# A change to a kernel

A Trainium2 kernel in Tile for eight cores. Each change is traced through the code before it is run; then its result is given, and at the end why.

## The inputs

From the reference program:

~~~python
D_MODEL = 1024
BATCH = 1
SEQ = 1024
DEPTH = 1
CONV_WIDTH = D_MODEL // 2
CONV_K = 3
N_HEADS = 4
HEAD_DIM = D_MODEL // 16
V_DIM = 2 * HEAD_DIM
ATTN_WIDTH = N_HEADS * V_DIM
N_BRANCH = 2
D_FF = 4 * D_MODEL
Q_BLOCK = 128
EPS = 1e-6
IN_WIDTH = 3 * CONV_WIDTH + 3 * ATTN_WIDTH + N_BRANCH * D_MODEL
kernel_name = "hybrid_shortconv_diffattn_alibi_encoder"
_drawn_inputs = setup_float32
def setup_float32(seed: int = 0) -> dict:
    key = jax.random.key(0)
    ks = jax.random.split(key, 12)
    f32 = jnp.float32
    n = lambda k, shp: jax.random.normal(k, shp, dtype=f32)
    return {
        "x": n(ks[0], (BATCH, SEQ, D_MODEL)),
        "w_in": n(ks[1], (DEPTH, D_MODEL, IN_WIDTH)) * D_MODEL ** -0.5,
        "b_gate": 0.01 * n(ks[2], (DEPTH, N_BRANCH, D_MODEL)),
        "conv_w": n(ks[3], (DEPTH, CONV_K, CONV_WIDTH)) * CONV_K ** -0.5,
        "w_conv_out": n(ks[4], (DEPTH, CONV_WIDTH, D_MODEL)) * CONV_WIDTH ** -0.5,
        "lambda_qk": 0.1 * n(ks[5], (DEPTH, 4, HEAD_DIM)),
        "subln_g": 1.0 + 0.02 * n(ks[6], (DEPTH, V_DIM)),
        "w_attn_out": n(ks[7], (DEPTH, ATTN_WIDTH, D_MODEL)) * ATTN_WIDTH ** -0.5,
        "w_o": n(ks[8], (DEPTH, D_MODEL, D_MODEL)) * D_MODEL ** -0.5,
        "norm_g": 1.0 + 0.02 * n(ks[9], (DEPTH, 4, D_MODEL)),
        "w_ff1": n(ks[10], (DEPTH, D_MODEL, D_FF)) * D_MODEL ** -0.5,
        "w_ff2": n(ks[11], (DEPTH, D_FF, D_MODEL)) * D_FF ** -0.5,
    }
def setup_float32(seed=0):
    import zlib
    import numpy as np
    out = dict(_drawn_inputs(seed))
    spreads = {}
    factors = {'b_gate': 8.0, 'subln_g': 5.575}
    for name, (base, spread) in spreads.items():
        noise = np.random.default_rng([zlib.crc32(name.encode()), seed]).standard_normal(out[name].shape)
        drawn = base * np.exp(spread * noise) if base else spread * noise
        out[name] = __import__('jax').numpy.asarray(drawn.astype(out[name].dtype))
    for name, factor in factors.items():
        out[name] = (out[name] * factor).astype(out[name].dtype)
    return out
def setup_inputs():
    return {k: jnp.asarray(v).astype(jnp.bfloat16) for k, v in setup_float32(0).items()}
~~~

## The kernel

This version passes the check below.

~~~python
import numpy as np
import ml_dtypes
import concourse.bass as bass
from concourse import mybir
from concourse.replica_groups import (
    CoreAddress,
    get_dma_mask_from_physical,
    logical_to_physical_core_id,
)
BF = mybir.dt.bfloat16
F32 = mybir.dt.float32
AF = mybir.ActivationFunctionType
ALU = mybir.AluOpType
AX = mybir.AxisListType
DEPTH = 4
GROUPS = [list(range(8))]
NH = 4
EPS = 1e-6
def input_shard_spec():
    return {}
def _tables():
    bf = ml_dtypes.bfloat16
    ident = np.eye(128, dtype=np.float32).astype(bf)
    qaug = np.zeros((33, 1024), np.float32)
    kaug = np.zeros((NH, 33, 1024), np.float32)
    kaug[:, 32, :] = 1.0
    dd = np.zeros((NH, 128, 128), np.float32)
    a = np.arange(128, dtype=np.float32)
    for r in range(8):
        sl = slice(r * 128, (r + 1) * 128)
        qaug[3 * r, sl] = 1.0
        qaug[3 * r + 1, sl] = 1.0
        qaug[3 * r + 2, sl] = a
    for h in range(NH):
        s = 2.0 ** (-8.0 * (h + 1) / NH)
        dd[h] = -s * np.abs(a[:, None] - a[None, :])
        for r in range(8):
            for kb in range(8):
                if r == kb:
                    continue
                sg = 1.0 if r > kb else -1.0
                sl = slice(kb * 128, (kb + 1) * 128)
                kaug[h, 3 * r, sl] = sg * s * a
                kaug[h, 3 * r + 1, sl] = sg * s * 128.0 * (kb - r)
                kaug[h, 3 * r + 2, sl] = -sg * s
    return ident, qaug.astype(bf), kaug.astype(bf), dd.astype(bf)
def kernel(tc, ins, outs):
    nc = tc.nc
    x, out = ins["x"][0], outs[0][0]
    w_in, b_gate, conv_w = ins["w_in"][0], ins["b_gate"][0], ins["conv_w"][0]
    w_co, lqk, subg = ins["w_conv_out"][0], ins["lambda_qk"][0], ins["subln_g"]
    w_ao, w_o, ng = ins["w_attn_out"][0], ins["w_o"][0], ins["norm_g"][0]
    w1, w2 = ins["w_ff1"][0], ins["w_ff2"][0]
    ident_np, qaug_np, kaug_np, dd_np = _tables()
    ident_d = nc.inline_tensor(ident_np, name="identtab")
    qaug_d = nc.inline_tensor(qaug_np, name="qaugtab")
    kaug_d = nc.inline_tensor(kaug_np.reshape(NH * 33, 1024), name="kaugtab")
    q_ = np.arange(128)
    pair_d = nc.inline_tensor((q_[:, None] % 64 == q_[None, :] % 64).astype(np.float32), name="pairtab")
    dd_d = nc.inline_tensor(dd_np.reshape(NH * 128, 128), name="ddtab")
    V, S, G, T, Y = nc.vector, nc.scalar, nc.gpsimd, nc.tensor, nc.sync
    ET = mybir.EngineType
    from contextlib import ExitStack
    with ExitStack() as st:
        cst = st.enter_context(tc.sbuf_pool(name="cst", bufs=1))
        big = st.enter_context(tc.sbuf_pool(name="big", bufs=1))
        wts = st.enter_context(tc.sbuf_pool(name="wts", bufs=1))
        act = st.enter_context(tc.sbuf_pool(name="act", bufs=1))
        wk = st.enter_context(tc.sbuf_pool(name="wk", bufs=2))
        pmm = st.enter_context(tc.psum_pool(name="pmm", bufs=5))
        ptr = st.enter_context(tc.psum_pool(name="ptr", bufs=3))
        def mmt(name="mm"):
            return pmm.tile([128, 512], F32, name=name, tag="mm")
        def trt(name="tr"):
            return ptr.tile([128, 1024], BF, name=name, tag="tr")
        def act_t(name="ac"):
            return ptr.tile([128, 512], F32, name=name, tag="tr")
        zr = act.tile([128, 4, 128], BF, name="zr")
        gr = [act.tile([128, 8, 128], BF, name=f"gr{n}") for n in range(2)]
        orv = act.tile([128, 8, 128], BF, name="orv")
        uT = [big.tile([128, 4, 8, 128], BF, name=f"uT{h}", tag=f"b{2 + h}") for h in range(2)]
        ccm = tc.collective(
            replica_groups=GROUPS, shared_outs=[zr[:], gr[0][:], gr[1][:], orv[:], uT[1][:]], sems=5)
        cc = ccm.__enter__()
        st.enter_context(tc.manual_schedule(engines={ET.PE, ET.SP, ET.Activation, ET.DVE, ET.Pool}))
        xr = big.tile([128, 4, 1024], BF, name="xr", tag="b0")
        xown = big.tile([128, 1024], BF, name="xown", tag="b1")
        uown = act.tile([128, 8, 128], BF, name="uown", tag="t4")
        def load_x(i):
            if i < 4:
                Y.dma_start(out=xr[:, i, :], in_=x[i * 128:(i + 1) * 128, :])
            else:
                Y.dma_start(out=xown[:], in_=x[bass.ds((pid & 3) * 128 + 512, 128), :])
        load_x(0)
        pid = Y.partition_id()
        head = pid // 2
        win = wts.tile([128, 8, 704], BF, name="win", tag="win")
        w_in_v = w_in.rearrange("(t p) c -> p t c", p=128)
        bases = {0: 1536, 64: 2048, 256: 512, 320: 0, 384: 1024}
        def load_w(c0):
            Y.dma_start(out=win[:, :, c0:c0 + 64], in_=w_in_v[:, :, bass.ds(pid * 64 + bases[c0], 64)])
        def load_wg(n):
            Y.dma_start(out=win[:, :, 448 + n * 128:576 + n * 128],
                        in_=w_in_v[:, :, bass.ds(pid * 128 + 3072 + n * 1024, 128)])
        g0 = cst.tile([128, 8], BF, name="g0")
        ident = cst.tile([128, 128], BF, name="ident")
        S.dma_start(out=ident[:], in_=ident_d[:, :])
        g0r = cst.tile([8, 128], BF, name="g0r")
        S.dma_start(out=g0r[:], in_=ng[0, :].rearrange("(t p) -> t p", p=128))
        load_x(4)
        load_w(0)
        load_w(64)
        load_x(1)
        load_x(2)
        load_x(3)
        Y.dma_start(out=win[:, :, 128:256], in_=w_in_v[:, :, bass.ds(head * 128 + 2560, 128)])
        kT = act.tile([128, 1024], BF, name="kT", tag="t2")
        qT = act.tile([128, 1024], BF, name="qT", tag="t1")
        Y.dma_start(out=qT[64:97, :], in_=qaug_d[:, :])
        Y.dma_start(out=kT[64:97, :], in_=kaug_d[bass.ds(head * 33, 33), :])
        ddt = cst.tile([128, 128], BF, name="ddt")
        Y.dma_start(out=ddt[:], in_=dd_d[bass.ds(head * 128, 128), :])
        load_wg(0)
        load_w(320)
        load_w(384)
        load_w(256)
        bgb = cst.tile([128, 2], BF, name="bgb")
        Y.dma_start(out=bgb[:], in_=b_gate[:, bass.ds(pid * 128, 128)].rearrange("n p -> p n"))
        cwb = cst.tile([128, 3], BF, name="cwb")
        for hf in range(2):
            Y.dma_start(out=cwb[hf * 64:(hf + 1) * 64, :],
                        in_=conv_w[:, bass.ds(pid * 64, 64)].rearrange("n p -> p n"))
        load_wg(1)
        lqb = cst.tile([128, 4, 64], BF, name="lqb")
        sgb = cst.tile([128, 1], BF, name="sgb")
        Y.dma_start(out=lqb[:].rearrange("p a b -> p (a b)"),
                    in_=lqk.flatten().unsqueeze(0).broadcast_to([128, 256]))
        Y.dma_start(out=sgb[:], in_=subg.rearrange("o p -> p o"))
        xo = act.tile([128, 1024], BF, name="xo")
        pairt = cst.tile([128, 128], F32, name="pairt")
        gb3 = cst.tile([128, 512], BF, name="gb3")
        gb = [cst.tile([128, 1024], BF, name=f"gb{gi}") for gi in (1, 2)]
        wco = wts.tile([128, 4, 1024], BF, name="wco")
        wao = wts.tile([128, 4, 1024], BF, name="wao")
        wo = wts.tile([128, 8, 1024], BF, name="wo", tag="wo")
        w1t = [wts.tile([128, 8, 512], BF, name=f"w1_{c}", tag=f"w1_{c}") for c in range(8)]
        wcov = w_co.rearrange("(r t q) c -> t r q c", t=4, q=16)
        waov = w_ao.rearrange("(t p) c -> p t c", p=128)
        wov = w_o.rearrange("(t p) c -> p t c", p=128)
        w1v = w1.rearrange("(t p) c -> p t c", p=128)
        w2v = w2.rearrange("(t p) c -> p t c", p=128)
        flight = []
        def paced(o, i):
            d = Y.dma_start(out=o, in_=i)
            if len(flight) >= DEPTH:
                tc.add_manual_dep(d.ins, flight[-DEPTH].ins.name,
                                  mybir.DependencyInfo(mybir.DependencyClass.Sync,
                                                       mybir.DependencyReason.DATA), reason="pace")
            flight.append(d)
        half = cst.tile([128, 1], F32, name="half")
        V.memset(half[:], -0.5)
        inner = act.tile([128, 514], BF, name="inner", tag="t9")
        hcs = act.tile([128, 512], BF, name="hcs")
        V.memset(hcs[:], 0.0)
        warm0 = mmt("warm0")
        for t in range(11):
            T.matmul(warm0[:], hcs[:, 0:128], hcs[:], start=True, stop=True)
        V.memset(inner[0:64, 0:1], 0.0)
        V.memset(inner[64:128, 513:514], 0.0)
        vt = act.tile([128, 8, 130], BF, name="vt", tag="t7")
        V.memset(vt[:, :, 128:130], 1.0)
        def rstd_of(ms_, n, name):
            r = wk.tile([128, n], F32, name=name, tag="rstr", bufs=4)
            t = wk.tile([128, n], F32, name=name + "t", tag="rst")
            G.tensor_scalar(t[:], ms_, EPS, None, ALU.add)
            G.tensor_tensor(r[:], t[:], half[:].broadcast_to([128, n]), ALU.pow)
            return r
        g0f = cst.tile([128, 8], F32, name="g0f")
        def fold(c0, n, ks=range(8)):
            for kt in ks:
                V.tensor_scalar(win[:, kt, c0:c0 + n], win[:, kt, c0:c0 + n], g0f[:, kt:kt + 1], None, ALU.mult)
        sqj = act.tile([128, 1024], BF, name="sqj")
        def x_tile(i):
            return xr[:, i, :] if i < 4 else xown[:]
        def x_stat(i):
            ssq = wk.tile([128, 1], F32, name="ssq", tag="ssq", bufs=4)
            S.activation(sqj[:], x_tile(i), AF.Square, scale=1.0 / 32, accum_out=ssq[:])
            return rstd_of(ssq[:], 1, "rx")
        def x_scale(i, r):
            V.tensor_scalar(x_tile(i), x_tile(i), r[:], None, ALU.mult)
        def x_tr(i):
            xt = x_tile(i)
            p = trt()
            for kt in range(8):
                T.transpose(p[:, kt * 128:(kt + 1) * 128], xt[:, kt * 128:(kt + 1) * 128], ident[:])
            dst = uT[0][:, i] if i < 4 else uown[:]
            V.tensor_copy(dst.rearrange("p k r -> p (k r)"), p[:])
        def proj_mm(p, c0, hf, ts=slice(0, 4), ks=range(8)):
            for kt in ks:
                T.matmul(p[:, ts.start * 128:ts.stop * 128].rearrange("p (j r) -> p j r", r=128),
                         win[:, kt, c0:c0 + 128], uT[hf][:, ts, kt, :], start=(kt == 0), stop=(kt == 7))
        def qk_evac(p, hf):
            sl = slice(hf * 512, (hf + 1) * 512)
            S.activation(qT[0:64, sl], p[0:64, :], AF.Copy, scale=0.125)
            V.tensor_copy(kT[0:64, sl], p[64:128, :])
        def v_mm(p, i):
            hf, t = divmod(i, 4)
            for kt in range(8):
                m = T.matmul(p[:, t * 128:(t + 1) * 128], uT[hf][:, t, kt, :],
                             win[:, kt, 128:256], start=(kt == 0), stop=(kt == 7))
            return m
        def v_evac(p, hf):
            S.activation(vt[:, hf * 4:(hf + 1) * 4, 0:128], p[:].rearrange("p (t c) -> p t c", t=4), AF.Copy)
        def conv_mm(p, c0, ks=range(8)):
            for kt in ks:
                for hf in range(2):
                    T.matmul(p[hf * 64:(hf + 1) * 64, :].rearrange("p (j r) -> p j r", r=128),
                             win[:, kt, c0:c0 + 64], uT[hf][:, :, kt, :],
                             start=(kt == 0), stop=(kt == 7))
        gT = [act.tile([128, 8, 128], BF, name=f"gT{n}") for n in range(2)]
        bgs = cst.tile([128, 2], F32, name="bgs")
        def gate_evac(p, n, hf):
            S.activation(gT[n][:, hf * 4:(hf + 1) * 4, :].rearrange("p a b -> p (a b)"), p[:],
                         AF.Tanh, scale=0.5, bias=bgs[:, n:n + 1])
        def gate_mm(p, n, hf, ks=range(8)):
            return proj_mm(p, 448 + n * 128, hf, ks=ks)
        pq = [mmt(f"pq{hf}") for hf in range(2)]
        pv_ = [mmt(f"pv{hf}") for hf in range(2)]
        rs = {}
        def fold_pool(c0, n, ks=slice(0, 8)):
            m = ks.stop - ks.start
            G.tensor_tensor(win[:, ks, c0:c0 + n], win[:, ks, c0:c0 + n],
                            g0[:, ks].unsqueeze(2).broadcast_to([128, m, n]), ALU.mult)
        def member(arm, r):
            return logical_to_physical_core_id(arm.logical - arm.logical % 8 + r, arm.node_id_4)
        order = [0, 4, 1, 2, 3]
        for i in order[:4]:
            rs[i] = x_stat(i)
        x_scale(0, rs[0])
        pg0 = trt("g0t")
        T.transpose(pg0[:, 0:8], g0r[:], ident[0:8, 0:8])
        x_scale(4, rs[4])
        x_tr(0)
        x_tr(4)
        for arm in tc.SwitchCoreId([ET.Pool], n=128):
            me = arm.logical % 8
            peers = [me // 4 * 4 + j for j in range(4)]
            total = 0
            for r in peers:
                peer = member(arm, r)
                to = CoreAddress.from_physical(peer)
                cc.remote_dma(uT[1][:, me % 4], uown[:], remote_sem=cc.sems[4], pid=to.pnc, routing_id=to.rid,
                              dma_engine_mask=get_dma_mask_from_physical(arm.pa.phys, peer))
                total += bin(get_dma_mask_from_physical(peer, arm.pa.phys)).count("1")
            cc.wait_inc(cc.sems[4], total, acquire=[uT[1][:]])
        V.tensor_copy(g0[:], pg0[:, 0:8])
        V.tensor_copy(g0f[:], g0[:])
        fold(0, 128)
        proj_mm(pq[0], 0, 0, slice(0, 1))
        x_scale(1, rs[1])
        x_tr(1)
        rs[3] = x_stat(3)
        x_scale(2, rs[2])
        proj_mm(pq[0], 0, 0, slice(1, 2))
        x_tr(2)
        fold(128, 128)
        v_mm(pv_[0], 0)
        proj_mm(pq[0], 0, 0, slice(2, 3))
        x_scale(3, rs[3])
        x_tr(3)
        v_mm(pv_[0], 1)
        v_mm(pv_[0], 2)
        proj_mm(pq[0], 0, 0, slice(3, 4))
        v_mm(pv_[0], 3)
        qk_evac(pq[0], 0)
        v_evac(pv_[0], 0)
        fold_pool(448, 128)
        V.tensor_scalar(bgs[:], bgb[:], 0.5, None, ALU.mult)
        pg = mmt("pg")
        gate_mm(pg, 0, 0)
        gate_evac(pg, 0, 0)
        proj_mm(pq[1], 0, 1)
        qk_evac(pq[1], 1)
        for i in range(4, 8):
            v_mm(pv_[1], i)
        v_evac(pv_[1], 1)
        fold_pool(320, 128)
        fold_pool(256, 64)
        fold_pool(576, 128)
        cws = cst.tile([128, 3], F32, name="cws")
        V.tensor_copy(cws[:], cwb[:])
        w2t = [None] * 8
        def load_w2(c):
            if c < 6:
                t = big.tile([128, 4, 1024], BF, name=f"w2_{c}", tag=f"b{c}")
            else:
                t = wts.tile([128, 4, 1024], BF, name=f"w2_{c}", tag=f"w1_{c - 6}")
            w2t[c] = t
            for k in range(4):
                paced(t[:, k, :], w2v[:, c * 4 + k, :])
        pT = [big.tile([128, 8, 512], BF, name=f"pT{hf}", tag=f"b{4 + hf}") for hf in range(2)]
        for gi in (1, 2):
            paced(gb[gi - 1][:], ng[gi, :].unsqueeze(0).broadcast_to([128, 1024]))
        Y.dma_start(out=pairt[:], in_=pair_d[:, :])
        for n in range(2):
            Y.dma_start(out=gb3[n * 64:(n + 1) * 64, :],
                        in_=ng[3, n * 512:(n + 1) * 512].unsqueeze(0).broadcast_to([64, 512]))
        paced(xo[:], x[bass.ds(pid * 128, 128), :])
        for t in range(4):
            paced(wco[:, t, :], wcov[t])
        for t in range(4):
            paced(wao[:, t, :], waov[:, t, :])
        for t in range(8):
            paced(wo[:, t, :], wov[:, t, :])
        for c in range(8):
            for k in range(4):
                paced(w1t[c][:, 2 * k:2 * k + 2, :], w1v[:, 2 * k:2 * k + 2, c * 512:(c + 1) * 512])
        load_w2(0)
        load_w2(1)
        mx = act.tile([128, 8, 2], F32, name="mx")
        mneg = act.tile([128, 8], BF, name="mneg")
        def s1(qb):
            for kh in range(2):
                p = mmt("s1")
                inb = (qb // 4 == kh)
                mm = T.matmul(p[:], qT[0:88, qb * 128:(qb + 1) * 128], kT[0:88, kh * 512:(kh + 1) * 512],
                              start=True, stop=not inb)
                if inb:
                    c = (qb % 4) * 128
                    mm = T.matmul(p[:, c:c + 128], ident[:], ddt[:], start=False, stop=True)
                V.reduce_max(mx[:, qb, kh:kh + 1], p[:], axis=AX.X)
            return mm
        def mrow(hf):
            sl = slice(hf * 4, hf * 4 + 4)
            V.tensor_reduce(mneg[:, sl], mx[:, sl, :], AX.X, ALU.max, negate=True)
            p = mmt("mr")
            for t in range(4):
                qb = hf * 4 + t
                T.matmul(p[:, t * 128:(t + 1) * 128], mneg[:, qb:qb + 1].broadcast_to([128, 128]),
                         ident[:], start=True, stop=True)
            S.activation(qT[96:97, hf * 512:hf * 512 + 256], p[96:97, 0:256], AF.Copy)
            V.tensor_copy(qT[96:97, hf * 512 + 256:(hf + 1) * 512], p[96:97, 256:512])
        def s2(hf, kbs):
            for kb in kbs:
                p = mmt("s2")
                inb = (kb // 4 == hf)
                mm = T.matmul(p[:], kT[0:97, kb * 128:(kb + 1) * 128], qT[0:97, hf * 512:(hf + 1) * 512],
                              start=True, stop=not inb)
                if inb:
                    c = (kb % 4) * 128
                    mm = T.matmul(p[:, c:c + 128], ident[:], ddt[:], start=False, stop=True)
                S.activation(pT[hf][:, kb, :], p[:], AF.Exp)
            return mm
        osend = act.tile([128, 8, 128], BF, name="osend")
        def pv(qb):
            hf, t = divmod(qb, 4)
            po = act_t("po")
            for kb in range(8):
                mm = T.matmul(po[:, 0:130], pT[hf][:, kb, t * 128:(t + 1) * 128], vt[:, kb, :],
                              start=(kb == 0), stop=(kb == 7))
            rl = wk.tile([128, 1], F32, name="rl", tag="rl")
            V.reciprocal(rl[:], po[:, 128:129])
            V.tensor_scalar(osend[:, qb, :], po[:, 0:128], rl[:], None, ALU.mult)
            return mm
        g12 = act.tile([128, 1024], BF, name="g12", tag="t6")
        xg2 = act.tile([128, 1024], BF, name="xg2")
        G.tensor_scalar(gb[0][:], gb[0][:], 0.5, None, ALU.mult)
        G.tensor_tensor(g12[:], gb[0][:], gb[1][:], ALU.mult)
        G.tensor_tensor(xg2[:], xo[:], gb[1][:], ALU.mult)
        s1(0)
        s1(1)
        ph = mmt("ph")
        conv_mm(ph, 320, range(0, 4))
        s1(2)
        conv_mm(ph, 320, range(4, 8))
        S.activation(hcs[:], ph[:], AF.Copy)
        s1(3)
        ph = mmt("ph")
        conv_mm(ph, 384, range(0, 4))
        s1(4)
        conv_mm(ph, 384, range(4, 8))
        mrow(0)
        s1(5)
        V.tensor_tensor(inner[:, 1:513], hcs[:], ph[:], ALU.mult)
        V.tensor_copy(inner[0:64, 513:514], inner[64:128, 1:2])
        V.tensor_copy(inner[64:128, 0:1], inner[0:64, 512:513])
        s2(0, range(0, 2))
        pb = mmt("pb")
        conv_mm(pb, 256, range(0, 4))
        s1(6)
        s2(0, range(2, 4))
        conv_mm(pb, 256, range(4, 8))
        bcs = act.tile([128, 512], BF, name="bcs", tag="t3")
        S.activation(bcs[:], pb[:], AF.Copy)
        s1(7)
        s2(0, range(4, 8))
        mrow(1)
        cv = [act.tile([128, 512], F32, name=f"cv{i}", tag=f"hb{i}") for i in range(2)]
        zT = act.tile([64, 8, 128], BF, name="zT", tag="t8")
        G.tensor_scalar(cv[0][:], inner[:, 0:512], cws[:, 0:1], None, ALU.mult)
        for t in range(1, 3):
            G.tensor_scalar(cv[1][:], inner[:, t:t + 512], cws[:, t:t + 1], None, ALU.mult)
            G.tensor_tensor(cv[0][:], cv[0][:], cv[1][:], ALU.add)
        for hf in range(2):
            sl = slice(hf * 64, (hf + 1) * 64)
            G.tensor_tensor(zT[:, hf * 4:(hf + 1) * 4, :].rearrange("p a b -> p (a b)"), cv[0][sl, :], bcs[sl, :],
                            ALU.mult)
        inc = cc.remote_dma_broadcast_einops(zr[:], zT[:].rearrange("p s f -> p (s f)"),
                                             remote_sem=cc.sems[0],
                                             rearrange="R (t q) (S f) -> S (R q) t f", sizes={"t": 4, "q": 16})
        cc.wait_inc(cc.sems[0], inc, acquire=[zr[:]])
        pv(0)
        pv(1)
        s2(1, range(0, 2))
        pv(2)
        s2(1, range(2, 4))
        pv(3)
        sgs = cst.tile([128, 1], F32, name="sgs")
        V.tensor_scalar(sgs[:], sgb[:], 0.8, None, ALU.mult)
        lp = cst.tile([128, 2, 64], F32, name="lp")
        V.tensor_tensor(lp[:], lqb[:, 0::2, :], lqb[:, 1::2, :], ALU.mult)
        ls = cst.tile([128, 2], F32, name="ls")
        V.reduce_sum(ls[:], lp[:], axis=AX.X)
        le = cst.tile([128, 2], F32, name="le")
        S.activation(le[:], ls[:], AF.Exp)
        neglam = cst.tile([128, 1], F32, name="neglam")
        V.scalar_tensor_tensor(neglam[:], le[:, 1:2], -0.2, le[:, 0:1], ALU.add, ALU.subtract)
        s2(1, range(4, 6))
        s2(1, range(6, 8))
        pg = mmt("pg")
        gate_mm(pg, 0, 1)
        gate_evac(pg, 0, 1)
        inc = cc.remote_dma_broadcast_einops(gr[0][:], gT[0][:], remote_sem=cc.sems[1],
                                             rearrange="R p S f -> S p R f")
        cc.wait_inc(cc.sems[1], inc, acquire=[gr[0][:]])
        for qb in range(4, 8):
            pv(qb)
        inc = cc.remote_dma_broadcast_einops(orv[:], osend[:], remote_sem=cc.sems[3],
                                             rearrange="R p S f -> S p R f")
        cc.wait_inc(cc.sems[3], inc, acquire=[orv[:]])
        for hf in range(2):
            pg = mmt("pg")
            gate_mm(pg, 1, hf)
            gate_evac(pg, 1, hf)
        pyc = [mmt(f"yc{hh}") for hh in range(2)]
        def y_conv(hh):
            for c4 in range(4):
                c = hh * 4 + c4
                for t in range(4):
                    T.matmul(pyc[hh][:, c4 * 128:(c4 + 1) * 128], wco[:, t, c * 128:(c + 1) * 128], zr[:, t, :],
                             start=(t == 0), stop=(t == 3))
        y_conv(0)
        for c in range(2, 6):
            load_w2(c)
        ovw = orv[:].rearrange("p (h j) f -> p h j f", j=2)
        oc = act.tile([128, 4, 128], BF, name="oc")
        V.scalar_tensor_tensor(oc[:], ovw[:, :, 1, :], neglam[:], ovw[:, :, 0, :], ALU.mult, ALU.add)
        osq = act.tile([128, 4, 128], BF, name="osq")
        oss = act.tile([128, 4], F32, name="oss")
        for h in range(4):
            V.scalar_tensor_tensor(osq[:, h, :], oc[:, h, :], 1.0 / 128, oc[:, h, :], ALU.mult, ALU.mult,
                                   accum_out=oss[:, h:h + 1])
        orr = rstd_of(oss[:], 4, "orr")
        inc = cc.remote_dma_broadcast_einops(gr[1][:], gT[1][:], remote_sem=cc.sems[2],
                                             rearrange="R p S f -> S p R f")
        cc.wait_inc(cc.sems[2], inc, acquire=[gr[1][:]])
        ccm.__exit__(None, None, None)
        y_conv(1)
        pt = trt("ot")
        for h in range(4):
            V.tensor_scalar(oc[:, h, :], oc[:, h, :], orr[:, h:h + 1], None, ALU.mult)
            T.transpose(pt[:, h * 128:(h + 1) * 128], oc[:, h, :], ident[:])
        oT = act.tile([128, 4, 128], BF, name="oT")
        V.tensor_scalar(oT[:].rearrange("p a b -> p (a b)"), pt[:, 0:512], sgs[:], None, ALU.mult)
        mg0 = act.tile([128, 8, 128], BF, name="mg0", tag="t8")
        for hh in range(2):
            V.scalar_tensor_tensor(mg0[:, hh * 4:(hh + 1) * 4, :], gr[0][:, hh * 4:(hh + 1) * 4, :], 1.0,
                                   pyc[hh][:].rearrange("p (c f) -> p c f", c=4), ALU.add, ALU.mult)
        mg1 = act.tile([128, 8, 128], BF, name="mg1", tag="t1")
        mg = act.tile([128, 8, 128], BF, name="mg", tag="t2")
        for hh in range(2):
            p = mmt("ya")
            for c4 in range(4):
                c = hh * 4 + c4
                for t in range(4):
                    T.matmul(p[:, c4 * 128:(c4 + 1) * 128], wao[:, t, c * 128:(c + 1) * 128], oT[:, t, :],
                             start=(t == 0), stop=(t == 3))
            sl = slice(hh * 4, (hh + 1) * 4)
            V.scalar_tensor_tensor(mg1[:, sl, :], gr[1][:, sl, :], 1.0,
                                   p[:].rearrange("p (c f) -> p c f", c=4), ALU.add, ALU.mult)
            V.tensor_tensor(mg[:, sl, :], mg0[:, sl, :], mg1[:, sl, :], ALU.add)
        cols = [(0, 512), (512, 384), (896, 128)]
        mp = [act_t("mp0"), act_t("mp1"), mmt("mp2")]
        for t in range(4):
            for n in (0, 1):
                a, w = cols[n]
                T.matmul(mp[n][:, 0:w], mg[:, t, :], wo[:, t, a:a + w], start=(t == 0), stop=False)
        for n in range(3):
            a, w = cols[n]
            for t in range(4 if n < 2 else 0, 8):
                T.matmul(mp[n][:, 0:w], mg[:, t, :], wo[:, t, a:a + w], start=(t == 0), stop=(t == 7))
        hp = [mmt("hp0"), mmt("hp1")]
        for n in range(2):
            for c in range(4):
                T.matmul(hp[n][:, c * 128:(c + 1) * 128], xg2[:, (n * 4 + c) * 128:(n * 4 + c + 1) * 128], ident[:],
                         start=(c == 0), stop=False)
        warm = mmt("warm")
        for t in range(5):
            T.matmul(warm[:], ident[:], wo[:, t, 0:512], start=True, stop=True)
        ms = act.tile([128, 4], F32, name="ms")
        V.memset(ms[:, 3:4], EPS)
        msum = act.tile([128, 1], F32, name="msum")
        m12 = act.tile([128, 1024], BF, name="m12", tag="t3")
        for n in range(3):
            a, w = cols[n]
            S.activation(sqj[:, 0:w], mp[n][:, 0:w], AF.Square, scale=0.5 / 32, accum_out=ms[:, n:n + 1])
            if n == 2:
                V.reduce_sum(msum[:], ms[:], axis=AX.X)
            V.tensor_tensor(m12[:, a:a + w], mp[n][:, 0:w], g12[:, a:a + w], ALU.mult)
        mr = act.tile([128, 1], F32, name="mr")
        G.tensor_tensor(mr[:], msum[:], half[:], ALU.pow)
        hb = [act.tile([128, 512], F32, name=f"hb{g}", tag=f"hb{g}") for g in range(2)]
        hss = act.tile([128, 2], F32, name="hss")
        hT = act.tile([128, 8, 128], BF, name="hT", tag="t4")
        dg = act.tile([128, 128], BF, name="dg")
        V.tensor_scalar(dg[:], ident[:], mr[:], None, ALU.mult)
        for n in range(2):
            for c in range(4):
                T.matmul(hp[n][:, c * 128:(c + 1) * 128], m12[:, (n * 4 + c) * 128:(n * 4 + c + 1) * 128], dg[:],
                         start=False, stop=(c == 3))
        S.activation(hT[:, 4:8, :].rearrange("p a b -> p (a b)"), hp[1][:], AF.Copy)
        V.tensor_copy(hT[:, 0:4, :].rearrange("p a b -> p (a b)"), hp[0][:])
        for g in range(2):
            for n in range(3):
                a, w = cols[n]
                i, b = (0, a) if n == 0 else (1, a - 512)
                dst = hb[g][i * 64:(i + 1) * 64, b:b + w]
                src = slice(g * 64, (g + 1) * 64)
                V.scalar_tensor_tensor(dst, mp[n][src, 0:w], mr[src, :], gb[0][src, a:a + w], ALU.mult, ALU.mult)
                V.tensor_tensor(dst, dst, xo[src, a:a + w], ALU.add)
            S.activation(sqj[:, 0:512], hb[g][:], AF.Square, accum_out=hss[:, g:g + 1])
        aT = wts.tile([128, 32, 128], BF, name="aT", tag="win")
        for c in range(8):
            p = mmt("f1")
            for f in range(4):
                for kt in range(8):
                    T.matmul(p[:, f * 128:(f + 1) * 128], w1t[c][:, kt, f * 128:(f + 1) * 128], hT[:, kt, :],
                             start=(kt == 0), stop=(kt == 7))
            if c == 4:
                ph = act_t("hs")
                T.matmul(ph[:, 0:2], pairt[:], hss[:], start=True, stop=True)
                msh = act.tile([128, 2], F32, name="msh")
                V.tensor_scalar(msh[:], ph[:, 0:2], 1.0 / 1024, EPS, ALU.mult, ALU.add)
                em = act.tile([128, 2], F32, name="em")
                V.scalar_tensor_tensor(em[:], msh[:], EPS, msh[:], ALU.mult, ALU.mult)
            rl_ = wk.tile([128, 512], BF, name="relu", tag="relu")
            S.activation(rl_[:], p[:], AF.Relu)
            V.tensor_tensor(aT[:, c * 4:(c + 1) * 4, :].rearrange("p a b -> p (a b)"), rl_[:], rl_[:], ALU.mult)
        load_w2(6)
        load_w2(7)
        oall = wts.tile([128, 2, 8, 512], BF, name="oall", tag="wo")
        ob = act.tile([128, 2, 512], BF, name="ob", tag="t6")
        fs = act.tile([128, 2], F32, name="fs")
        ccm = tc.collective(replica_groups=GROUPS, shared_outs=[oall[:]], sems=2)
        cc = ccm.__enter__()
        outv = out.rearrange("(r g q) (n c) -> g n q r c", g=2, q=64, n=2)
        def ff2(fp, g, ts):
            for t in ts:
                for n in range(2):
                    T.matmul(fp[n * 64:(n + 1) * 64, :], aT[:, t, g * 64:(g + 1) * 64],
                             w2t[t // 4][:, t % 4, n * 512:(n + 1) * 512], start=(t == 0), stop=(t == 31))
        fps = [mmt(f"fp{g}") for g in range(2)]
        ff2(fps[0], 0, range(16))
        ff2(fps[1], 1, range(16))
        ff2(fps[0], 0, range(16, 32))
        ff2(fps[1], 1, range(16, 22))
        for g in range(2):
            fp = fps[g]
            S.activation(sqj[:, 0:512], fp[:], AF.Square, accum_out=fs[:, g:g + 1])
            fg = act.tile([128, 512], F32, name=f"fg{g}", tag=f"t{1 + g}")
            V.tensor_tensor(fg[:], fp[:], gb3[:], ALU.mult)
            pf = act_t("fst")
            T.matmul(pf[:, 0:1], pairt[:], fs[:, g:g + 1], start=True, stop=True)
            if g == 0:
                ff2(fps[1], 1, range(22, 32))
            fr0 = act.tile([128, 1], F32, name=f"fr0{g}")
            V.tensor_scalar(fr0[:], pf[:, 0:1], 1.0 / 1024, em[:, g:g + 1], ALU.mult, ALU.add)
            fr = act.tile([128, 1], F32, name=f"fr{g}")
            G.tensor_tensor(fr[:], fr0[:], half[:], ALU.pow)
            V.scalar_tensor_tensor(ob[:, g, :], fg[:], fr[:], hb[g][:], ALU.mult, ALU.add)
            for arm in tc.SwitchCoreId([ET.Pool], n=128):
                me = arm.logical % 8
                if me:
                    peer = logical_to_physical_core_id(arm.logical - me, arm.node_id_4)
                    to = CoreAddress.from_physical(peer)
                    mask = get_dma_mask_from_physical(arm.pa.phys, peer)
                    cc.remote_dma(oall[:, g, me, :], ob[:, g, :], remote_sem=cc.sems[g],
                                  pid=to.pnc, routing_id=to.rid, dma_engine_mask=mask)
                else:
                    cc.wait_entry_barrier(synchronizes=[oall[:, g]])
                    total = 0
                    for r in range(1, 8):
                        src = logical_to_physical_core_id(arm.logical + r, arm.node_id_4)
                        total += bin(get_dma_mask_from_physical(src, arm.pa.phys)).count("1")
                    cc.wait_inc(cc.sems[g], total, acquire=[oall[:, g]])
            with tc.If(pid == 0):
                for n in range(2):
                    Y.dma_start(out=outv[g, n, :, 0, :], in_=ob[n * 64:(n + 1) * 64, g, :])
                for n in range(2):
                    Y.dma_start(out=outv[g, n, :, 1:8, :], in_=oall[n * 64:(n + 1) * 64, g, 1:8, :])
        ccm.__exit__(None, None, None)
~~~

## The check

Each version is built for the chip and then run in the instruction-level simulator with its race detector on. The run must end, and the outputs must be finite and agree with the reference within bounds. A version can fail by a data race, a semaphore race, a deadlock, NaN or inf, wrong values, a read of memory that it has not written, or a refusal by the build. The simulator fills memory that was never written with NaN and refuses most reads of bytes that still belong to an earlier tile. Tile gives a tile its slot at its first write; tiles of one tag take their slots in the order in which the code first writes them, while other ready work may be reordered; a deadlock over slots is found when the kernel is built. The race detector takes semaphore waits and drains, with what follows from them, as order. Queue order serves between TensorE's matmuls and transposes, except in the row-tile case below; on another engine it does not order a compute instruction's write after an earlier compute instruction's read, whatever the distance. It also counts as data races, when nothing orders them, two engines on one PSUM bank and 32-partition quadrant, reads included; two matmuls from different row tiles of one tiling mode into one bank and quadrant; and two Pool instructions in which different Q7 cores both read or both write the same 16 partitions, the cores being counted from each operand's start partition. A wait on an engine's compute instruction covers its earlier compute instructions. Most reads of SBUF or PSUM bytes last written under another tensor's name are refused, padding included.

## Change 1, to the kernel above

~~~diff
--- before.py
+++ after.py
@@ -97,20 +97,20 @@
         win = wts.tile([128, 8, 704], BF, name="win", tag="win")
         w_in_v = w_in.rearrange("(t p) c -> p t c", p=128)
         bases = {0: 1536, 64: 2048, 256: 512, 320: 0, 384: 1024}
-        def load_w(c0):
-            Y.dma_start(out=win[:, :, c0:c0 + 64], in_=w_in_v[:, :, bass.ds(pid * 64 + bases[c0], 64)])
-        def load_wg(n):
-            Y.dma_start(out=win[:, :, 448 + n * 128:576 + n * 128],
-                        in_=w_in_v[:, :, bass.ds(pid * 128 + 3072 + n * 1024, 128)])
+        def load_w(c0, dma=Y.dma_start):
+            dma(out=win[:, :, c0:c0 + 64], in_=w_in_v[:, :, bass.ds(pid * 64 + bases[c0], 64)])
+        def load_wg(n, dma=Y.dma_start):
+            dma(out=win[:, :, 448 + n * 128:576 + n * 128],
+                in_=w_in_v[:, :, bass.ds(pid * 128 + 3072 + n * 1024, 128)])
         g0 = cst.tile([128, 8], BF, name="g0")
         ident = cst.tile([128, 128], BF, name="ident")
         S.dma_start(out=ident[:], in_=ident_d[:, :])
         g0r = cst.tile([8, 128], BF, name="g0r")
         S.dma_start(out=g0r[:], in_=ng[0, :].rearrange("(t p) -> t p", p=128))
         load_x(4)
+        load_x(1)
         load_w(0)
         load_w(64)
-        load_x(1)
         load_x(2)
         load_x(3)
         Y.dma_start(out=win[:, :, 128:256], in_=w_in_v[:, :, bass.ds(head * 128 + 2560, 128)])
@@ -120,22 +120,10 @@
         Y.dma_start(out=kT[64:97, :], in_=kaug_d[bass.ds(head * 33, 33), :])
         ddt = cst.tile([128, 128], BF, name="ddt")
         Y.dma_start(out=ddt[:], in_=dd_d[bass.ds(head * 128, 128), :])
-        load_wg(0)
-        load_w(320)
-        load_w(384)
-        load_w(256)
         bgb = cst.tile([128, 2], BF, name="bgb")
-        Y.dma_start(out=bgb[:], in_=b_gate[:, bass.ds(pid * 128, 128)].rearrange("n p -> p n"))
         cwb = cst.tile([128, 3], BF, name="cwb")
-        for hf in range(2):
-            Y.dma_start(out=cwb[hf * 64:(hf + 1) * 64, :],
-                        in_=conv_w[:, bass.ds(pid * 64, 64)].rearrange("n p -> p n"))
-        load_wg(1)
         lqb = cst.tile([128, 4, 64], BF, name="lqb")
         sgb = cst.tile([128, 1], BF, name="sgb")
-        Y.dma_start(out=lqb[:].rearrange("p a b -> p (a b)"),
-                    in_=lqk.flatten().unsqueeze(0).broadcast_to([128, 256]))
-        Y.dma_start(out=sgb[:], in_=subg.rearrange("o p -> p o"))
         xo = act.tile([128, 1024], BF, name="xo")
         pairt = cst.tile([128, 128], F32, name="pairt")
         gb3 = cst.tile([128, 512], BF, name="gb3")
@@ -150,8 +138,8 @@
         w1v = w1.rearrange("(t p) c -> p t c", p=128)
         w2v = w2.rearrange("(t p) c -> p t c", p=128)
         flight = []
-        def paced(o, i):
-            d = Y.dma_start(out=o, in_=i)
+        def paced(out, in_):
+            d = Y.dma_start(out=out, in_=in_)
             if len(flight) >= DEPTH:
                 tc.add_manual_dep(d.ins, flight[-DEPTH].ins.name,
                                   mybir.DependencyInfo(mybir.DependencyClass.Sync,
@@ -193,8 +181,12 @@
             p = trt()
             for kt in range(8):
                 T.transpose(p[:, kt * 128:(kt + 1) * 128], xt[:, kt * 128:(kt + 1) * 128], ident[:])
-            dst = uT[0][:, i] if i < 4 else uown[:]
-            V.tensor_copy(dst.rearrange("p k r -> p (k r)"), p[:])
+            return p
+        def x_evac(i, p):
+            dst = (uT[0][:, i] if i < 4 else uown[:]).rearrange("p k r -> p (k r)")
+            if i in (2, 3):
+                return S.activation(dst, p[:], AF.Copy)
+            return V.tensor_copy(dst, p[:])
         def proj_mm(p, c0, hf, ts=slice(0, 4), ks=range(8)):
             for kt in ks:
                 T.matmul(p[:, ts.start * 128:ts.stop * 128].rearrange("p (j r) -> p j r", r=128),
@@ -233,15 +225,22 @@
                             g0[:, ks].unsqueeze(2).broadcast_to([128, m, n]), ALU.mult)
         def member(arm, r):
             return logical_to_physical_core_id(arm.logical - arm.logical % 8 + r, arm.node_id_4)
-        order = [0, 4, 1, 2, 3]
-        for i in order[:4]:
+        tr = {}
+        for i in (0, 4, 1):
             rs[i] = x_stat(i)
-        x_scale(0, rs[0])
         pg0 = trt("g0t")
         T.transpose(pg0[:, 0:8], g0r[:], ident[0:8, 0:8])
+        V.tensor_copy(g0[:], pg0[:, 0:8])
+        V.tensor_copy(g0f[:], g0[:])
+        x_scale(0, rs[0])
+        tr[0] = x_tr(0)
+        x_evac(0, tr[0])
         x_scale(4, rs[4])
-        x_tr(0)
-        x_tr(4)
+        tr[4] = x_tr(4)
+        fold_pool(0, 64)
+        x_scale(1, rs[1])
+        sent = x_evac(4, tr[4])
+        tr[1] = x_tr(1)
         for arm in tc.SwitchCoreId([ET.Pool], n=128):
             me = arm.logical % 8
             peers = [me // 4 * 4 + j for j in range(4)]
@@ -253,32 +252,28 @@
                               dma_engine_mask=get_dma_mask_from_physical(arm.pa.phys, peer))
                 total += bin(get_dma_mask_from_physical(peer, arm.pa.phys)).count("1")
             cc.wait_inc(cc.sems[4], total, acquire=[uT[1][:]])
-        V.tensor_copy(g0[:], pg0[:, 0:8])
-        V.tensor_copy(g0f[:], g0[:])
-        fold(0, 128)
+        fold(64, 64)
+        x_evac(1, tr[1])
+        for i in (2, 3):
+            rs[i] = x_stat(i)
+        fold_pool(128, 128, slice(4, 8))
         proj_mm(pq[0], 0, 0, slice(0, 1))
-        x_scale(1, rs[1])
-        x_tr(1)
-        rs[3] = x_stat(3)
         x_scale(2, rs[2])
+        tr[2] = x_tr(2)
+        x_evac(2, tr[2])
         proj_mm(pq[0], 0, 0, slice(1, 2))
-        x_tr(2)
-        fold(128, 128)
+        x_scale(3, rs[3])
+        tr[3] = x_tr(3)
+        x_evac(3, tr[3])
+        fold(128, 128, range(4))
         v_mm(pv_[0], 0)
         proj_mm(pq[0], 0, 0, slice(2, 3))
-        x_scale(3, rs[3])
-        x_tr(3)
         v_mm(pv_[0], 1)
+        proj_mm(pq[0], 0, 0, slice(3, 4))
         v_mm(pv_[0], 2)
-        proj_mm(pq[0], 0, 0, slice(3, 4))
+        qk_evac(pq[0], 0)
         v_mm(pv_[0], 3)
-        qk_evac(pq[0], 0)
         v_evac(pv_[0], 0)
-        fold_pool(448, 128)
-        V.tensor_scalar(bgs[:], bgb[:], 0.5, None, ALU.mult)
-        pg = mmt("pg")
-        gate_mm(pg, 0, 0)
-        gate_evac(pg, 0, 0)
         proj_mm(pq[1], 0, 1)
         qk_evac(pq[1], 1)
         for i in range(4, 8):
@@ -286,7 +281,9 @@
         v_evac(pv_[1], 1)
         fold_pool(320, 128)
         fold_pool(256, 64)
+        fold_pool(448, 128)
         fold_pool(576, 128)
+        V.tensor_scalar(bgs[:], bgb[:], 0.5, None, ALU.mult)
         cws = cst.tile([128, 3], F32, name="cws")
         V.tensor_copy(cws[:], cwb[:])
         w2t = [None] * 8
@@ -299,6 +296,18 @@
             for k in range(4):
                 paced(t[:, k, :], w2v[:, c * 4 + k, :])
         pT = [big.tile([128, 8, 512], BF, name=f"pT{hf}", tag=f"b{4 + hf}") for hf in range(2)]
+        flight.extend([sent] * DEPTH)
+        for c0 in (320, 384, 256):
+            load_w(c0, paced)
+        load_wg(0, paced)
+        Y.dma_start(out=bgb[:], in_=b_gate[:, bass.ds(pid * 128, 128)].rearrange("n p -> p n"))
+        for hf in range(2):
+            Y.dma_start(out=cwb[hf * 64:(hf + 1) * 64, :],
+                        in_=conv_w[:, bass.ds(pid * 64, 64)].rearrange("n p -> p n"))
+        load_wg(1, paced)
+        Y.dma_start(out=lqb[:].rearrange("p a b -> p (a b)"),
+                    in_=lqk.flatten().unsqueeze(0).broadcast_to([128, 256]))
+        Y.dma_start(out=sgb[:], in_=subg.rearrange("o p -> p o"))
         for gi in (1, 2):
             paced(gb[gi - 1][:], ng[gi, :].unsqueeze(0).broadcast_to([128, 1024]))
         Y.dma_start(out=pairt[:], in_=pair_d[:, :])
@@ -394,6 +403,9 @@
         S.activation(bcs[:], pb[:], AF.Copy)
         s1(7)
         s2(0, range(4, 8))
+        pg = mmt("pg")
+        gate_mm(pg, 0, 0)
+        gate_evac(pg, 0, 0)
         mrow(1)
         cv = [act.tile([128, 512], F32, name=f"cv{i}", tag=f"hb{i}") for i in range(2)]
         zT = act.tile([64, 8, 128], BF, name="zT", tag="t8")
~~~

### Trace

1. The diff, hunk by hunk.
   - `load_w` and `load_wg` take a `dma` argument. `load_x(1)` moves ahead of the `load_w(0)` and `load_w(64)` calls.
   - The early loads of `win` columns 256:448 and 448:704 and of `bgb`, `cwb`, `lqb`, `sgb` are removed.
   - `paced` has its parameters renamed to `out`, `in_`.
   - `x_tr` now returns its PSUM tile (tag "tr"), and the new `x_evac` copies it out, on ScalarE for i = 2, 3.
   - The prologue is reordered: `g0`/`g0f` are made earlier, `fold_pool(0, 64)` and `fold(64, 64)` replace `fold(0, 128)`, and columns 128:256 are split between Pool (kt 4..7) and VectorE (kt 0..3).
   - The gate-0 half-0 projection moves to after `s2(0, range(4, 8))`. `fold_pool(448, 128)` and the `bgs` line join the later folds.
   - After the `pT` line, `flight.extend([sent] * DEPTH)` is added, followed by the removed loads.

2. Helper signatures. `load_w(c0, paced)` calls `dma(out=..., in_=...)`, and `paced(out, in_)` accepts those keywords. Inside `paced` the name `out` shadows the kernel output only locally. Older calls such as `paced(xo[:], ...)` are positional. `load_w(0)` still uses `Y.dma_start`. `pid` is assigned before any call. This closes.

3. The "tr" tag, 3 slots. First writes run `pg0`, `tr[0]`, `tr[4]`, `tr[1]`, `tr[2]`, `tr[3]`. `tr[1]` needs the slot of `pg0`, whose last reader, `V.tensor_copy(g0[:], pg0[:, 0:8])`, precedes it in the code. `tr[2]` needs the slot of `tr[0]`, freed by `x_evac(0, tr[0])`. `tr[3]` needs the slot of `tr[4]`, freed by `sent = x_evac(4, tr[4])`. No cycle forms.

4. The ScalarE evacuation. `S.activation(dst, p[:], AF.Copy)` reads bf16 from PSUM and writes bf16 into SBUF `uT[0]`. The Trainium skill's PSUM page lets ScalarE read any dtype there. Legal.

5. Statistics. Tag "rstr" has 4 slots and is written in the order 0, 4, 1, 2, 3. The fifth needs the slot of `rs[0]`, last read by `x_scale(0, rs[0])`, which comes earlier in the code. "ssq" behaves the same way: its reader is the `ms_ + EPS` instruction directly after. Closes.

6. Folds of columns 0:256. `fold_pool(0, 64)` and `fold(64, 64)` together cover 0:128 once. `fold_pool(128, 128, slice(4, 8))` covers kt 4..7 and `fold(128, 128, range(4))` covers kt 0..3, each once. `g0` and `g0f` are written before all four, and the loads of 0:128 and 128:256 stand far above. `v_mm(pv_[0], 0)` follows both halves of the second fold. Closes.

7. The send of `uown`. `x_evac(4, tr[4])` writes it in the code before the `SwitchCoreId` block reads it, so Tile's read-after-write edge holds. `uT[1]` is still acquired by `cc.wait_inc(cc.sems[4], total, acquire=[uT[1][:]])` before `proj_mm(pq[1], 0, 1)`. Closes.

8. The pacing. `flight` begins with four copies of `sent`, so the first four paced loads depend on that VectorE copy through `flight[-DEPTH].ins.name`. `load_w(320)` sees length 4 and index -4 is `sent`. The fourth paced load sees `[sent, 320, 384, 256]` and takes `sent`; the fifth, `load_wg(1, paced)`, takes the load of 320. `sent` does not depend on any of them through this list. No cycle arises here.

9. Are the late folds still behind their loads? The code order after the change is:
   - `v_evac(pv_[1], 1)`
   - `fold_pool(320, 128)`, `fold_pool(256, 64)`, `fold_pool(448, 128)`, `fold_pool(576, 128)`
   - `V.tensor_scalar(bgs[:], bgb[:], 0.5, ...)`
   - `V.tensor_copy(cws[:], cwb[:])`
   - `w2t`, the definition of `load_w2`, `pT`
   - `flight.extend([sent] * DEPTH)`
   - `for c0 in (320, 384, 256): load_w(c0, paced)`, `load_wg(0, paced)`, the `bgb` and `cwb` DMAs, `load_wg(1, paced)`.
   
   The loads are traced after the folds. Tile records dependences in the order in which the code is traced, so each load gets a write-after-read and write-after-write edge behind the fold; the fold gets no edge behind the load.

10. Who writes those bytes before the fold? For `win[:, 0:8, 320:448]` the only earlier writers in the original were `load_w(320)` and `load_w(384)`, both removed from the head. Remaining earlier writes to `win` cover 0:64, 64:128 and 128:256 only. So `fold_pool(320, 128)` reads 8 × 128 columns that nothing has written. The same holds for 256:320, 448:576 and 576:704. `win` is the first tile of tag "win", so no earlier contents belong to it, and the simulator's fill there is NaN.

11. `bgb` and `cwb`. The `bgs` line reads `bgb[:]`, whose first write is now the DMA several lines below. Likewise `cws` reads `cwb`. Neither tile has any write before its first read, so neither even has a slot at that point. `bgs` would be NaN and feeds `bias=bgs[:, n:n + 1]` of every `gate_evac`, so `gT`, `gr` and the output would follow. How the builder reports a tile with no write before its read is not shown.

12. Further consequence. The late loads overwrite the folded regions with raw weights, so the conv and gate projections would use `win` without `g0`. That would be wrong values, but it comes after the unwritten read.

13. Remaining moves. `lqb` and `sgb` are read only at the `sgs`/`lp` lines, after their new DMAs. The moved gate takes a "mm" slot between `s2(0, range(4, 8))` and `mrow(1)`, evacuated at once into `gT[0][:, 0:4]`; the broadcast of `gT[0]` comes after `gate_evac(pg, 0, 1)`. Both close.

14. Weighing. The reads in steps 10 and 11 are certain on every schedule, because program order puts the readers before the only writers. NaN spreading and unfolded weights are consequences of them. The forecast is a failure by reading memory that was never written, first at `fold_pool(320, 128)` or at the reads of `bgb` and `cwb`.

Verdict before the run: it reads memory that it has not written, or goes out of bounds (chance of passing: 3 in 100).

### Result

The version read memory that it had not written, or went out of bounds.

~~~text
concourse.bass_interp.WorkerFailure: Worker process crashed during simulation: 1 (exit code 1), 2 (exit code 1), 3 (exit code 1), 5 (exit code 1), 7 (exit code 1), 8 (exit code 1)
Worker 1 raised RuntimeError: Attempt to read data for sbuf tensor win_132 (id: 15) accessed memory that's uninitialized
(The other workers' errors are in this exception's `raised`, and on stderr.)
~~~

## Trying a fix

Steps 9 and 10 already found this fault: the message's `win_132` (id: 15) is the tile `win`, read by `fold_pool(320, 128)` before its relocated loads. Step 11 names the same slip for `bgb` and `cwb`. All these readers have to follow the late DMAs.

~~~diff
--- before.py
+++ after.py
@@ -280,11 +280,4 @@
             v_mm(pv_[1], i)
         v_evac(pv_[1], 1)
-        fold_pool(320, 128)
-        fold_pool(256, 64)
-        fold_pool(448, 128)
-        fold_pool(576, 128)
-        V.tensor_scalar(bgs[:], bgb[:], 0.5, None, ALU.mult)
-        cws = cst.tile([128, 3], F32, name="cws")
-        V.tensor_copy(cws[:], cwb[:])
         w2t = [None] * 8
         def load_w2(c):
@@ -309,4 +302,11 @@
                     in_=lqk.flatten().unsqueeze(0).broadcast_to([128, 256]))
         Y.dma_start(out=sgb[:], in_=subg.rearrange("o p -> p o"))
+        fold_pool(320, 128)
+        fold_pool(256, 64)
+        fold_pool(448, 128)
+        fold_pool(576, 128)
+        V.tensor_scalar(bgs[:], bgb[:], 0.5, None, ALU.mult)
+        cws = cst.tile([128, 3], F32, name="cws")
+        V.tensor_copy(cws[:], cwb[:])
         for gi in (1, 2):
             paced(gb[gi - 1][:], ng[gi, :].unsqueeze(0).broadcast_to([128, 1024]))
~~~

Each fold and the `bgs` and `cws` lines now follow the DMAs that write their inputs, so Tile orders them behind those loads, and raw weights no longer land over folded ones. The order within each engine's queue stays the same, and the four copies of `sent` still pace the loads. No tile or slot is added. The risk left is a fault in the reordered prologue or the moved gate that the first read hid. Chance of passing: 90 in 100.

The patched version passed the check.

The run confirms that the folds, `bgs` and `cws` now find written inputs, and that no fault of the reordered prologue or of the moved gate shows in the simulator; the patched version was not run on a chip. The patch cures the fault and keeps the late, paced loads. Moving the block of loads above `fold_pool(320, 128)` would give the same order of instructions; the two hunks are the two halves of one move.

## Why change 1 failed

Tile records dependencies in the order of the code, so a reader cannot wait for a load written below it; the load is held behind the reader instead. The refusal of unwritten bytes comes from the check's statement. Before the change, the head loads stood above every fold and above the `bgs` and `cws` lines.

A chip would be harmed too, though this was not run: `bgs` and `cws` would be made from leftover bytes, and the folds would scale leftover bytes that the raw weights then overwrite, so the projections would lack `g0`.

The trace in hindsight. Step 10, prepared by step 9, decided it. Step 11's doubt about the builder is partly settled: the error came during simulation, so the build did not refuse the unwritten `bgb` and `cwb`. How the simulator would report them stays open. The NaN that steps 11 and 14 follow onward is not seen, because the simulator refused the read itself. Step 12's missing `g0` was not observed, and its cause is gone in the patched version. The pass supports the closings of steps 3 to 8 and 13 in the simulator only.

To carry over. When loads are moved later in a Tile kernel, check for each loaded column range and small tile that its first reader, here the in-place folds and the `bgs` and `cws` lines, still comes after the load in the code.
